# A change to a kernel

A Trainium2 kernel in raw Bass. Each change is traced through the code before it is run; then its result is given, and at the end why.

## The inputs

From the reference program:

~~~python
D_MODEL = 1024
BATCH = 1
SEQ = 512
DEPTH = 2
GRID_W = 64
CTX_LEN = 256
EPS = 1e-6
FOURIER_HEADS = 4
FOURIER_HEAD_DIM = D_MODEL // 8
FOURIER_WIDTH = FOURIER_HEADS * FOURIER_HEAD_DIM
HEAD_DIM = 64
N_Q_HEADS = (D_MODEL // 2) // HEAD_DIM
N_KV_HEADS = 2
GQA_GROUP = N_Q_HEADS // N_KV_HEADS
ATTN_WIDTH = N_Q_HEADS * HEAD_DIM
KV_WIDTH = N_KV_HEADS * HEAD_DIM
Q_END = FOURIER_WIDTH + ATTN_WIDTH
IN_WIDTH = Q_END + 2 * KV_WIDTH
MIX_WIDTH = FOURIER_WIDTH + ATTN_WIDTH
WINDOW = 128
BLOCK = 128
ROPE_THETA = 10000.0
POOL_WINDOWS = (2, 4, 8, 16)
POOL_GROUP = D_MODEL // len(POOL_WINDOWS)
FFN_HIDDEN = ((-(-8 * D_MODEL // 3)) + 255) // 256 * 256
N_EVEN = (DEPTH + 1) // 2
N_ODD = DEPTH // 2
DEPTH_2 = 1
MEM_LEN = 256
NSA_HEADS = 8
NSA_KV_HEADS = 2
NSA_GROUP = NSA_HEADS // NSA_KV_HEADS
SB_HEADS = 8
MIX_WIDTH_2 = (NSA_HEADS + SB_HEADS) * HEAD_DIM
CMP_LEN = 32
CMP_STRIDE = 16
CMP_HIDDEN = 256
SEL_BLOCK = 64
SEL_TOPK = 16
WINDOW_2 = 512
Q_BLOCK = 128
def setup_inputs(seed=0):
    out = dict(first_inputs(seed))
    for name, value in second_inputs(seed + 1).items():
        if name != "x":
            out[name + "_2"] = value
    return out
def setup_inputs(seed=0):
    import zlib
    import numpy as np
    out = dict(_drawn_inputs(seed))
    spreads = {}
    factors = {'ctx': 3.263,
     'norm_mix_g': 3.261,
     'attn_sink': 64.0,
     'nsa_q_norm_2': 8.0,
     'nsa_kc_norm_2': 8.0,
     'nsa_ks_norm_2': 8.0,
     'nsa_kw_norm_2': 8.0,
     'cmp_pos_k_2': 8.0,
     'cmp_pos_v_2': 3.285,
     'mem_x_norm_2': 8.0,
     'mem_kv_norm_2': 8.0,
     'mem_q_norm_2': 8.0,
     'mem_k_norm_2': 8.0,
     'ffn2_norm_2': 3.237}
    for name, (base, spread) in spreads.items():
        noise = np.random.default_rng([zlib.crc32(name.encode()), seed]).standard_normal(out[name].shape)
        drawn = base * np.exp(spread * noise) if base else spread * noise
        out[name] = __import__('jax').numpy.asarray(drawn.astype(out[name].dtype))
    for name, factor in factors.items():
        out[name] = (out[name] * factor).astype(out[name].dtype)
    return out
~~~

## The kernel

This version passes the check below. Parts that the changes do not touch are left out, as marked.

~~~python
from contextlib import ExitStack
import numpy as np
import concourse.bass as bass
from concourse import mybir
ALU = mybir.AluOpType
ACT = mybir.ActivationFunctionType
AXX = mybir.AxisListType.X
F32 = mybir.dt.float32
F32R = mybir.dt.float32r
BF16 = mybir.dt.bfloat16
I32 = mybir.dt.int32
P = 128
T = 512
# ... lines 14 to 19 left out
SLOT = 2048
NEG = -1e30
EPS = 1e-6
# ... lines 23 to 31 left out
CST = {"ident": 0, "ones": 128, "bd": 256, "eps": 384, "one": 385, "freq": 386, "valid": 387, "zero": 388, "half": 389, "pick": 390}
NCST = 394
# ... lines 34 to 50 left out
    def up(self, *keys):
        return self._raise(1, keys)
# ... lines 53 to 58 left out
        self.kind, self.src, self.tag = kind, src, tag
# ... lines 60 to 65 left out
        src = A["ada_w"][layer, k * 256:(k + 1) * 256, j * 1024:(j + 1) * 1024]
# ... lines 67 to 120 left out
def program(nc, A, out, tables):
    ctx = ExitStack()
    with ctx:
        def signal(name):
            return Signal(ctx.enter_context(nc.semaphore(name)), tables.setdefault(name, {}))
        MM, ST, SC, PT, AO = (signal(n) for n in ("pe_product", "pe_statistic", "pe_scores", "pe_turned", "pe_attended"))
        WHI, AX, AE, EX, AF = (signal(n) for n in ("act_weight_hi", "act_split", "act_copied", "act_exp", "act_function"))
        WLO, VX, VE, VS, VA, VF = (signal(n) for n in ("dve_weight_lo", "dve_split", "dve_copied", "dve_softmax",
                                                       "dve_modulation", "dve_result"))
# ... lines 130 to 133 left out
        LAND = {n: signal("landed_" + n) for n in ("consts", "mem", "x", "ctx", "masks", "b1", "kTs", "kcTs", "band", "b2", "w2c",
                                                   "sel", "pos", "ksT", "kwT", "out")}
        def sb(name, shape, dt=F32, stack=ctx):
            return stack.enter_context(nc.sbuf_tensor(name, shape, dt))
# ... lines 138 to 140 left out
        pb = [ps[:, i * 512:(i + 1) * 512] for i in range(8)]
# ... lines 142 to 146 left out
        raw = [sbr(f"raw{i}", [P, SLOT]) for i in range(2)]
        acc = sbr("acc", [P, 1024])
        vec = sbr("vec", [P, NVEC])
        cst = sbr("cst", [P, NCST])
# ... lines 151 to 157 left out
        tmp = [sbr(f"tmp{i}", [P, 512]) for i in range(4)]
        ssum = sbr("ssum", [P, 512])
        sm = sbr("sm", [P, 2, 16])
        hs = sbr("hs", [P, 6, 8])
# ... lines 162 to 167 left out
        part = ExitStack()
# ... lines 169 to 175 left out
        part = ExitStack()
# ... lines 177 to 208 left out
        q2 = sb("q2", [P, 4, T], F32, second)
        ksT = sb("ksT", [P, 2, T], F32, second)
        kwT = sb("kwT", [P, 2, T], F32, second)
# ... lines 212 to 214 left out
        rcol = sb("rcol", [P, 4], F32, second)
        qsT = sb("qsT", [P, 4, T], F32, second)
        ksbT = sb("ksbT", [P, 4, T], F32, second)
        vsb = sb("vsb", [P, 4, T], F32, second)
        kcC = sb("kcC", [P, 2 * NCMP], F32, second)
        vcC = sb("vcC", [32, 256], F32, second)
        hid = sb("hid", [P, 2, 2 * NCMP], F32, second)
        part = ExitStack()
        kcr = sb("kcr", [P, 2, T], F32, part)
        kb = sb("kb", [P, 16, 2 * NCMP], F32, part)
        kbh = sb("kbh", [P, 16, 2 * NCMP], F32R, part)
        kbl = sb("kbl", [P, 16, 2 * NCMP], F32R, part)
# ... lines 227 to 232 stand in the diff
        pt2 = sb("pt2", [P, 2, 4 * T], F32, part)
        part.close()
        second.close()
        part = ExitStack()
        qm = sb("qm", [P, 2, T], F32, part)
        pr3 = sb("pr3", [P, 2, 4, LC], F32, part)
        pt3 = sb("pt3", [P, 2, 2 * T], F32, part)
        oh = sb("oh", [P, 2, T], F32R, part)
# ... lines 241 to 245 left out
        gq8, eh = cf[:, 0:1], hs[:, 5, 0:4]
# ... lines 247 to 249 left out
        ident = cst[:, 0:128]
        def v_(name, c=0, w=1):
            return vec[:, VEC[name][0] + c:VEC[name][0] + c + w]
        def k_(name):
            return cst[:, CST[name]:CST[name] + 1]
# ... lines 255 to 265 left out
        before = {c: chunks[i - 1] for i, c in enumerate(chunks) if i}
# ... lines 267 to 274 left out
        def act_weights(e, u):
            while at["act"] < len(worder) and worder[at["act"]] <= u:
# ... lines 277 to 281 left out
                e.copy(wh[k % 2][:, 0:n], raw[i % 2][:, 0:n]).then_inc(*WHI.up(i))
# ... lines 283 to 288 left out
        def pool_unit(e, i):
            layer, j, k = units[i].tag
            e.wait_ge(*RAW[i % 2][i])
            for kk in range(2):
                w = raw[i % 2][:, kk * 1024:(kk + 1) * 1024]
                col = sc[:, 2 * k + kk, 0:1]
                if 2 * k + kk == 0:
                    e.wait_ge(*MM[("ada", *before[layer, j])])
                    e.tensor_scalar(acc[:, :], w, col, None, ALU.mult).then_inc(*GA.up((i, kk)))
                else:
                    e.tensor_scalar(w, w, col, None, ALU.mult).then_inc(*GA.up(("row", i, kk)))
                    e.wait_ge(*GA["row", i, kk])
                    e.tensor_tensor(acc[:, :], acc[:, :], w, ALU.add).then_inc(
                        *GA.up((i, kk), *([i, ("sum", layer, j, k)] if kk else [])))
        def dve_units(e, u):
            while at["dve"] <= u:
# ... lines 305 to 308 left out
                r = raw[i % 2]
# ... lines 310 to 313 left out
                elif units[i].kind == "ada":
                    layer, j, k = units[i].tag
                    e.wait_ge(*RAW[i % 2][i])
                    for kk in range(2):
                        w = r[:, kk * 1024:(kk + 1) * 1024]
                        col = sc[:, 2 * k + kk, 0:1]
                        if 2 * k + kk == 0:
# ... lines 321 to 323 left out
                            e.tensor_scalar(acc[:, :], w, col, None, ALU.mult).then_inc(*VA.up((i, kk)))
                        else:
                            e.wait_ge(*(VA[i, 0] if kk else rows_summed(max(p for p in range(i) if units[p].kind == "ada"), 1)))
                            e.scalar_tensor_tensor(out=acc[:, :], in0=w, scalar=col, in1=acc[:, :], op0=ALU.mult,
                                                   op1=ALU.add).then_inc(*VA.up((i, kk), *([i, ("sum", layer, j, k)] if kk else [])))
        def dve_quarter(e, i, q):
# ... lines 330 to 333 left out
            m = e.tensor_tensor(wl[s][:, c], raw[i % 2][:, c], wh[s][:, c].bitcast(F32), ALU.subtract)
# ... lines 335 to 364 left out
        def pe_modulation(e, layer, j, bank=7):
# ... lines 366 to 371 left out
        def dve_modulation(e, layer, j, bank=7):
# ... lines 373 to 375 left out
            e.tensor_tensor(ada[layer][:, j * 8:j * 8 + 8], pb[bank][:, 256:512:32], v_("ab1" if layer else "ab0", j * 8, 8),
                            ALU.add).then_inc(*VA.up(("m", layer, j)))
# ... lines 378 to 392 left out
        def pe_proj(e, bank, u, col, src_h, src_l, stage=None, nk=NC, k0=0, start=True, stop=True, n=T, kw=0):
# ... lines 394 to 419 left out
        def pe_sums(e, key, src, heads, n, at=0):
# ... lines 421 to 424 left out
            m.then_inc(*ST.up(("sums", key)))
        def act_root(e, key, i, heads, n, mean, at=0):
            nb = (n + P - 1) // P
            w = P if nb > 1 else n
            e.wait_ge(*ST["sums", key])
            e.activation(hs[0:w, i, 0:nb * heads], pb[7][0:w, at:at + nb * heads], ACT.Sqrt,
                         bias=cst[0:w, CST["eps"]:CST["eps"] + 1], scale=1.0 / mean).then_inc(*AF.up(("root", key)))
        def dve_token_term(e, stage):
            e.wait_ge(*(AF["root", stage] if stage == 3 else ST["sums", stage]))
            e.tensor_scalar(eh, pb[7][:, 0:4], EPS / D, EPS * EPS, ALU.mult, ALU.add).then_inc(*VF.up(("token term", stage)))
        def dve_head_mean(e, key, i, stage):
            e.wait_ge(*ST["sums", key])
            e.wait_ge(*VF["token term", stage])
            e.scalar_tensor_tensor(out=hs[:, i, :].rearrange("p (b h) -> p b h", h=2),
                                   in0=pb[7][:, 8 * i:8 * i + 8].rearrange("p (b h) -> p b h", h=2), scalar=1.0 / 64,
                                   in1=eh.unsqueeze(2).broadcast_to([P, 4, 2]), op0=ALU.mult, op1=ALU.add).then_inc(
                                       *VF.up(("mean", key)))
        def act_head_root(e, key, i):
            e.wait_ge(*VF["mean", key])
            e.activation(hs[:, i, :], hs[:, i, :], ACT.Sqrt).then_inc(*AF.up(("root", key)))
        def act_head_in(e, key, bank, dst, sq):
            e.wait_ge(*MM["in2", key])
            e.activation(tmp[sq][:, :], pb[bank], ACT.Square).then_inc(*AF.up(("square", key)))
            e.copy(dst, pb[bank]).then_inc(*AE.up(("raw", key)))
        def dve_inverse(e, key, i, heads, n):
            nb = (n + P - 1) // P
            w = P if nb > 1 else n
            h = hs[0:w, i, 0:nb * heads]
            e.wait_ge(*AF["root", key])
            e.reciprocal(h, h).then_inc(*VF.up(("inverse", key)))
        def pe_spread(e, key, i, heads, n, bank, o=0):
# ... lines 456 to 462 left out
            m.then_inc(*ST.up(("spread", key)))
        def act_squares(e, key, src, n, ready, tmp_free, ssum_free):
            e.wait_ge(*ready)
            for c in range(NC):
                if c == 0:
                    if ssum_free:
                        e.wait_ge(*ssum_free)
                    e.activation(ssum[:, 0:n], src[:, c, 0:n], ACT.Square).then_inc(*AF.up(("square", key, c)))
                else:
                    if c > 2:
                        e.wait_ge(*VF["square", key, c - 2])
                    elif tmp_free:
                        e.wait_ge(*tmp_free)
                    e.activation(tmp[2 + c % 2][:, 0:n], src[:, c, 0:n], ACT.Square).then_inc(*AF.up(("square", key, c)))
        def dve_squares(e, key, n):
            for c in range(1, NC):
                e.wait_ge(*AF["square", key, c])
                if c > 1:
                    e.wait_ge(*VF["square", key, c - 1])
                e.tensor_tensor(ssum[:, 0:n], ssum[:, 0:n], tmp[2 + c % 2][:, 0:n], ALU.add).then_inc(*VF.up(("square", key, c)))
# ... lines 483 to 490 left out
        def dve_norm(e, key, src, n, factor, shift, dh, dl, bank):
            def scaled(c):
                if c > 2:
                    e.wait_ge(*VX[key, c - 3])
                e.scalar_tensor_tensor(out=tmp[c % 3][:, 0:n], in0=src[:, c, 0:n], scalar=factor(c), in1=pb[bank][:, 0:n],
                                       op0=ALU.mult, op1=ALU.mult).then_inc(*VF.up(("scaled", key, c)))
            e.wait_ge(*ST["spread", key])
# ... lines 498 to 510 left out
        def dve_factors(e, o, g, src, j, key):
            e.scalar_tensor_tensor(out=cf[:, o:o + 8], in0=src[:, j * 8:j * 8 + 8], scalar=1.0, in1=v_(g, 0, 8), op0=ALU.add,
                                   op1=ALU.mult).then_inc(*VF.up(("factors", key)))
        def dve_head_scaled(e, key, src, gain, n, bank=6):
            e.wait_ge(*ST["spread", key])
            e.scalar_tensor_tensor(out=src, in0=src, scalar=gain, in1=pb[bank][:, 0:n], op0=ALU.mult,
                                   op1=ALU.mult).then_inc(*VF.up(("normed", key)))
        def pe_head_spread(e, key, i, n, bank=6):
            e.wait_ge(*VF["inverse", key])
            pe_spread(e, key, i, 2, n, bank)
        def pe_rope(e, key, rot, src, n=T, bank=5):
            e.matmul(pb[bank][:, 0:n], rot, src, start=True, stop=True).then_inc(*ST.up(("rot", key)))
        def dve_rope(e, key, i, src, cos, sin, scale, n=T, bank=5):
            e.wait_ge(*ST["rot", key])
            e.scalar_tensor_tensor(out=tmp[i][:, 0:n], in0=pb[bank][:, 0:n], scalar=scale, in1=sin, op0=ALU.mult,
                                   op1=ALU.mult).then_inc(*VF.up(("rotated", key)))
            e.scalar_tensor_tensor(out=src, in0=src, scalar=scale, in1=cos, op0=ALU.mult, op1=ALU.mult).then_inc(
                *VF.up(("rope a", key)))
            e.wait_ge(*VF["rope a", key])
            e.tensor_tensor(src, src, tmp[i][:, 0:n], ALU.add).then_inc(*VF.up(("rope", key)))
# ... lines 531 to 559 left out
        def dve_max(e, J):
            for g in range(J.heads):
# ... lines 562 to 565 left out
                else:
                    e.tensor_reduce(m, ps[:, o:o + J.width], AXX, ALU.max).then_inc(*VS.up((J.name, "raw max", J.n, g)))
                    e.wait_ge(*VS[J.name, "raw max", J.n, g])
                    e.tensor_scalar(m, m, J.sink[:, g:g + 1], -1.0, ALU.max, ALU.mult).then_inc(
# ... lines 570 to 581 left out
        def dve_scale(e, J):
            nh = J.heads
            rs, es = sm[:, J.par, 4:4 + nh], sm[:, J.par, 8:8 + nh]
            if J.sink is not None:
                e.wait_ge(*EX[J.name, "sink", J.n, nh - 1])
                e.tensor_tensor(rs, rs, es, ALU.add).then_inc(*VS.up((J.name, "sum", J.n)))
# ... lines 588 to 590 left out
            e.reciprocal(rs, rs).then_inc(*VS.up((J.name, "inverse", J.n)))
            e.wait_ge(*VS[J.name, "inverse", J.n])
            if J.gate is not None:
                e.tensor_tensor(rs, rs, J.gate, ALU.mult).then_inc(*VS.up((J.name, "gated", J.n)))
# ... lines 595 to 668 left out
                e.tensor_tensor(ssum[:, :], ssum[:, :], tmp[2 + c % 2][:, :], ALU.add).then_inc(*VF.up(("square", stage, c)))
        def act_split_x(e, key, c, gain, dh=xh):
            e.activation(dh[:, c, :], xT[:, c, :], ACT.Identity, scale=gain).then_inc(*AX.up((key, c)))
        def dve_split_x(e, key, c, gain, dh=xh, dl=xl):
# ... lines 673 to 897 left out
            e.tensor_tensor(x[:, :, 0:256], x[:, :, 0:256], x[:, :, 256:512], ALU.add).then_inc(*VF.up(("sums", n)))
# ... lines 899 to 1123 left out
        GATE_BANK, GATE_COPY = (5, 4), (tmp[3], ssum)
# ... lines 1125 to 1154 left out
        def pe_first_gates(e, f):
# ... lines 1156 to 1176 left out
            m.then_inc(*ST.up(("turned", "shift", f)))
            e.wait_ge(*VF["inverse", stage])
            pe_spread(e, stage, 1, 1, T, 6)
            pe_proj(e, GATE_BANK[1], u, P, *gained[f]).then_inc(*MM.up((f, 1), ("w", u)))
        def pe_pool_sums(e):
# ... lines 1182 to 1184 left out
            m.then_inc(*ST.up(("sums", "pool")))
# ... lines 1186 to 1190 left out
        def dve_shifted(e, f):
            e.wait_ge(*ST["turned", "shift", f])
# ... lines 1193 to 1195 left out
        def pe_ffn(e, f, stage):
            for g in range(NF // 2):
# ... lines 1198 to 1201 left out
                elif g == 0:
# ... lines 1203 to 1206 left out
                    if f == 4:
                        e.wait_ge(*VF["square", "memory", 7])
# ... lines 1209 to 1217 left out
                for cc in range(2):
# ... lines 1219 to 1226 left out
                    if i == 0 and f == 4:
                        e.wait_ge(*VF["inverse", "memory"])
# ... lines 1229 to 1295 left out
        def dve_gate(e, f, i):
# ... lines 1297 to 1302 left out
            src, roots = (GATE_COPY[i][:, :], pb[6]) if f < 3 else (pb[i % 2], rsx)
            e.tensor_tensor(tmp[i % 2][:, :], src, roots, ALU.mult).then_inc(*VF.up(("gate", f, i)))
        def dve_ffn(e, f, coef, each):
            for g in range(NF // 2):
# ... lines 1307 to 1320 left out
                if g == 0 and f == 4:
                    e.wait_ge(*ST["spread", "memory"])
                    e.tensor_copy(rsx, pb[6]).then_inc(*VF.up("roots"))
                    e.wait_ge(*VF["roots"])
# ... lines 1325 to 1327 left out
                for cc in range(2):
# ... lines 1329 to 1335 left out
                    e.tensor_tensor(t, pb[2 + cc], t, ALU.mult).then_inc(*VF.up(("up", f, i)))
# ... lines 1337 to 1360 left out
        def pool_gates(e, f):
            for i in range(NF):
                t = tmp[i % 2][:, :]
                e.wait_ge(*AF["gate", f, i])
                e.tensor_tensor(t, t, rsx, ALU.mult).then_inc(*GP.up(("gate", f, i)))
# ... lines 1366 to 1410 left out
        def pe_pool(e):
# ... lines 1412 to 1417 left out
            e.wait_ge(*VF["square", 1, 7])
# ... lines 1419 to 1429 left out
        def act_pool_square(e, c):
# ... lines 1431 to 1433 left out
            if 2 < c < 6:
                e.wait_ge(*GP["square", "pool", c - 2])
            dst = ssum if c == 0 else tmp[2 + c % 2] if c < 6 else tmp[c - 6]
            e.activation(dst[:, :], xT[:, c, :], ACT.Square).then_inc(*AF.up(("square", "pool", c)))
# ... lines 1438 to 1448 left out
        def dve_pool(e):
            def put(g):
                e.wait_ge(*MM["pool", "mixed", g])
                for b in range(4):
                    m = e.scalar_tensor_tensor(out=mixed[:, b, g * 256:(g + 1) * 256],
                                               in0=pb[ZB[g][b // 2]][:, (b % 2) * 256:(b % 2 + 1) * 256],
                                               scalar=hs[:, 0, b:b + 1], in1=acc[:, g * 256:(g + 1) * 256], op0=ALU.mult,
                                               op1=ALU.add)
                m.then_inc(*VE.up(("pool", g)))
            e.tensor_tensor(cf[:, 40:48], ada[1][:, 16:24], v_("pscale", 0, 8), ALU.mult).then_inc(*VF.up("pool gains"))
            dve_inverse(e, 1, 0, 1, T)
            e.wait_ge(*AE["pool", "shift", 1])
            e.wait_ge(*VF["inverse", 1])
# ... lines 1462 to 1477 left out
        def pool_squares(e, stage, parts, n=NC - 1):
            for c in range(1, n):
                e.wait_ge(*AF["square", stage, c])
                if c > 1:
                    e.wait_ge(*GP["square", stage, c - 1])
                e.tensor_tensor(ssum[:, :], ssum[:, :], parts[c % 2], ALU.add).then_inc(*GP.up(("square", stage, c)))
        def act_both(e, c):
# ... lines 1485 to 1488 left out
            e.activation(dst, xT[:, c, :], ACT.Square, scale=v_("fin", c)).then_inc(*AF.up(("ss2", c)))
            act_split_x(e, "n3", c, cf[:, c:c + 1])
        def dve_both(e, c):
            if c:
# ... lines 1493 to 1495 left out
                e.tensor_tensor(ss2, ss2, tmp[c % 2][:, :], ALU.add).then_inc(*VF.up(("ss2", c)))
            dve_split_x(e, "n3", c, cf[:, c:c + 1])
        def pe_both_sums(e):
            e.wait_ge(*VF["square", 2, 7])
# ... lines 1500 to 1502 left out
            m.then_inc(*ST.up("both sums"))
        def act_both_root(e):
            h, h2 = hs[:, 2, 0:4], hs[:, 2, 4:8]
            e.wait_ge(*ST["both sums"])
            e.activation(h, pb[7][:, 0:4], ACT.Sqrt, bias=k_("eps"), scale=1.0 / D).then_inc(*AF.up("root first"))
            e.wait_ge(*VF["second mean"])
            e.activation(h2, h2, ACT.Sqrt, bias=k_("eps")).then_inc(*AF.up("root second"))
        def dve_both_inverse(e):
            h, h2 = hs[:, 2, 0:4], hs[:, 2, 4:8]
            e.wait_ge(*AF["root first"])
            e.reciprocal(h, h).then_inc(*VF.up("inverse first"))
            e.wait_ge(*VF["inverse first"])
            e.scalar_tensor_tensor(out=h2, in0=pb[7][:, 4:8], scalar=1.0 / D, in1=h, op0=ALU.mult, op1=ALU.mult).then_inc(
                *VF.up("second half mean"))
            e.wait_ge(*VF["second half mean"])
            e.tensor_tensor(h2, h2, h, ALU.mult).then_inc(*VF.up("second mean"))
            e.wait_ge(*AF["root second"])
            e.reciprocal(h2, h2).then_inc(*VF.up("inverse second"))
            e.wait_ge(*VF["inverse second"])
            e.tensor_tensor(h2, h2, h, ALU.mult).then_inc(*VF.up("inverse both"))
        def pe_both_spread(e):
            e.wait_ge(*VF["inverse both"])
            pe_spread(e, "second", 2, 1, T, 6, o=4)
            pe_spread(e, "first", 2, 1, T, 5)
        def dve_both_spread(e):
            e.wait_ge(*ST["spread", "second"])
            e.tensor_copy(rsx, pb[6]).then_inc(*VF.up("both roots"))
            e.wait_ge(*ST["spread", "first"])
            for c in range(NC):
                e.scalar_tensor_tensor(out=xT[:, c, :], in0=xT[:, c, :], scalar=v_("fin", c), in1=pb[5], op0=ALU.mult,
                                       op1=ALU.mult).then_inc(*VF.up(("final", c)))
            e.wait_ge(*VF["both roots"])
        def pe_head_sums(e, key, sq, at, free, n=T):
# ... lines 1536 to 1541 stand in the diff
        def pe_cmp(e, z, k):
            u = of["cmp", z, k]
            hi, lo = halves(u)
            e.wait_ge(*WLO[u])
            if k == 0:
                e.wait_ge(*VX["blocks", z])
            for kk in range(8):
                m = mm3(e, pb[3][0:2 * NCMP, 0:256], kbh[:, 8 * k + kk, :], kbl[:, 8 * k + kk, :], hi[:, kk, :], lo[:, kk, :],
                        k == 0 and kk == 0, k == 1 and kk == 7)
            m.then_inc(*MM.up(("w", u), *([("cmp", z)] if k else [])))
        def pe_cmp_turn(e, z):
            e.wait_ge(*AF["gelu", z])
            for f in range(2):
                m = e.transpose(pb[3][:, f * 64:f * 64 + 2 * NCMP], hidt[0:2 * NCMP, f * P:(f + 1) * P],
                                cst[0:2 * NCMP, 0:2 * NCMP])
            m.then_inc(*ST.up(("turned", "hid", z)))
        def pe_w_in(e):
            u = of["q2", 0]
            e.wait_ge(*WLO[u])
            e.wait_ge(*VF[3, "residual", 5])
            pe_proj2(e, (0, 1), u, xh, xl, "n4", [("in2", "q0"), ("in2", "q1")])
            e.wait_ge(*VF["square", 3, 7])
            pe_sums(e, 3, ssum, 1, T)
# ... lines 1565 to 1576 stand in the diff
                for b in range(4):
                    m = e.matmul(pb[bank][:, b * P:(b + 1) * P], sel[rows33, b * P:(b + 1) * P], src, start=True, stop=True)
                m.then_inc(*ST.up(("angles", z)))
            u = of["q2", 2]
# ... lines 1581 to 1597 stand in the diff
            u = of["ks"]
            e.wait_ge(*WLO[u])
            e.wait_ge(*VF["compressed", 0])
            pe_proj(e, 0, u, 0, xh, xl).then_inc(*MM.up(("in2", "ks")))
# ... lines 1602 to 1625 stand in the diff
                m = mm3(e, pb[0][0:24, :], hi[:, k, P:P + 24], lo[:, k, P:P + 24], xh[:, k, :], xl[:, k, :], k == 0, k == NC - 1)
            m.then_inc(*MM.up(("in2", "gates"), ("w", u)))
            e.wait_ge(*AE["raw", "kw"])
            e.wait_ge(*AE["hid", 0])
            e.wait_ge(*LAND["w2c"]["w2c"])
            for f in range(2):
                m = e.matmul(pb[1][:, 0:2 * NCMP], w2c[:, 0, f, :], hid[:, f, :], start=f == 0, stop=f == 1)
            m.then_inc(*MM.up(("in2", "kc")))
            e.wait_ge(*VE["scaled", "vw"])
            e.wait_ge(*AE["values", "vs"])
            pe_values(e, "vw", tmp[0], T, 4)
            pe_cmp(e, 1, 0)
            e.wait_ge(*VF["rotated", "ks"])
            pe_rope2(e, "kw", kwT[:, 0, :])
            n = 2 * NCMP
            for s, name in enumerate(("sq", "sk")):
                for y in range(2):
                    u = of[name, y]
                    sides = name == "sq" and y == 1
                    if not sides:
                        e.wait_ge(*WLO[u])
                    for cc in range(2):
# ... lines 1648 to 1650 left out
                        if name == "sq" and c == 0:
                            e.wait_ge(*VE["scaled", "gates"])
                        elif name == "sq" and c == 1:
# ... lines 1654 to 1656 left out
                        else:
                            e.wait_ge(*VE["sq", 2 + c])
                        pe_proj(e, cc, u, cc * P, xh, xl).then_inc(*MM.up(("in2", name, c), *([("w", u)] if cc else [])))
                        if name == "sq" and c == 0:
                            pe_head_sums(e, "kc", 0, 0, VF["mean", "kw"], n)
                        elif name == "sq" and c == 1:
                            for b in range(4):
                                m = e.transpose(pb[2][:, b * 24:(b + 1) * 24], tmp[1][0:24, b * P:(b + 1) * P], cst[0:24, 0:24])
                            m.then_inc(*ST.up(("turned", "gates")))
                            e.wait_ge(*VF["normed", "kw"])
                            pe_head_spread(e, "kc", 3, n)
                        elif name == "sq" and c == 2:
                            pe_cmp_turn(e, 1)
                            e.wait_ge(*VF["rotated", "kw"])
                            for j in range(2):
                                pe_rope2(e, ("kc", j), kcC[:, j * NCMP:(j + 1) * NCMP], NCMP, "kc", 5 + 2 * j)
                    if name == "sq" and y == 0:
                        pe_cmp(e, 1, 1)
                    elif name == "sq":
# ... lines 1676 to 1683 left out
            for tb in range(4):
                e.wait_ge(*(AF["sigmoid"], AE["hid", 1], AE["values", "vw"], AE["sv", (0, 0)])[tb])
# ... lines 1686 to 1697 left out
        def act_late_values(e, tb):
            e.wait_ge(*MM["sv", 1, tb])
            e.activation(vsb[:, tb, 256:512], late_values(tb), ACT.Identity, scale=rcol[:, tb:tb + 1]).then_inc(
# ... lines 1701 to 1709 left out
        def act_hid(e, z):
            e.wait_ge(*ST["turned", "hid", z])
            if z:
                e.wait_ge(*MM["in2", "kc"])
            e.copy(hid[:, :, :], pb[3][:, 0:128].rearrange("p (f n) -> p f n", f=2)[:, :, 0:2 * NCMP]).then_inc(
                *AE.up(("hid", z)))
        def act_w_in(e):
            n = 2 * NCMP
            act_ahead(e, of["q2", 0])
            act_head_in(e, "q0", 0, q2[:, 0, :], 0)
            act_head_in(e, "q1", 1, q2[:, 1, :], 1)
# ... lines 1721 to 1745 stand in the diff
            act_hid(e, 0)
            act_ahead(e, of["cmp", 1, 0])
            e.wait_ge(*MM["in2", "kc"])
            e.copy(kcC[:, :], pb[1][:, 0:n]).then_inc(*AE.up("kc"))
            e.wait_ge(*AE["kc"])
            e.wait_ge(*ST["turned", "vw"])
            e.activation(tmp[0][:, 0:n], kcC[:, :], ACT.Square).then_inc(*AF.up(("square", "kc")))
            act_values(e, "vw", pb[4], T, v2w)
            act_ahead(e, of["sq", 0])
            act_root(e, "kc", 3, 2, n, 64)
            e.wait_ge(*ST["turned", "gates"])
            e.activation(gts[:, :, :], pb[2][:, 0:96].rearrange("p (a b) -> p a b", a=4), ACT.Sigmoid).then_inc(*AF.up("sigmoid"))
            act_weight_sides(e, of["sq", 1])
            act_gelu(e, 1)
            act_ahead(e, of["sq", 1])
# ... lines 1761 to 1766 left out
            for tb in range(4):
                e.wait_ge(*MM["sv", 0, tb])
                e.activation(vsb[:, tb, 0:256], pb[2 + tb % 3][:, 0:256], ACT.Identity,
                             scale=rcol[:, tb:tb + 1]).then_inc(*AE.up(("sv", (0, tb))))
# ... lines 1771 to 1773 left out
        def dve_angles(e):
# ... lines 1775 to 1780 left out
            pi = float(np.float32(3.1415925))
# ... lines 1782 to 1784 left out
            step(e.tensor_scalar(ang, ang, cst[rows33, CST["freq"]:CST["freq"] + 1], None, ALU.mult))
            for parts in turns():
                last()
                step(e.tensor_scalar(ni, ang, float(parts[0]), None, ALU.mult))
                last()
                step(e.tensor_copy(nf, ni))
                for p in parts[1:]:
                    last()
                    step(e.scalar_tensor_tensor(out=ang, in0=nf, scalar=-float(p), in1=ang, op0=ALU.mult, op1=ALU.add))
# ... lines 1794 to 1796 left out
            step(e.tensor_scalar(nf, ang, float(np.pi / 2), None, ALU.add))
            last()
            step(e.tensor_scalar(an[rows33, 3, :], nf, pi, float(-2 * np.pi), ALU.is_gt, ALU.mult))
            last()
            step(e.tensor_tensor(nf, nf, an[rows33, 3, :], ALU.add))
            last()
            e.tensor_scalar(nf, nf, pi, -pi, ALU.min, ALU.max).then_inc(*VF.up("angles"))
        def dve_compressed(e, z, key):
            e.wait_ge(*MM["in2", key])
            e.tensor_tensor(kcr[:, z, :], pb[z], rsm[:, :], ALU.mult).then_inc(*VF.up(("compressed", z)))
        def dve_blocks(e, z):
            e.wait_ge(*VF["compressed", z])
            for j in range(2):
                rows = slice(j * 64, (j + 1) * 64)
                for par in range(2):
                    for half in range(2):
# ... lines 1813 to 1816 left out
                        m = e.tensor_tensor(dst, src[:, par], pe, ALU.add)
# ... lines 1818 to 1823 left out
        def dve_stick_in(e, name, c):
            e.wait_ge(*MM["in2", name, c])
            if name == "sq":
                e.scalar_tensor_tensor(out=qsT[:, c, :], in0=pb[c % 2], scalar=0.125, in1=rsm[:, :], op0=ALU.mult,
                                       op1=ALU.mult).then_inc(*VE.up((name, c)))
            else:
                e.tensor_tensor(ksbT[:, c, :], pb[c % 2], rsm[:, :], ALU.mult).then_inc(*VE.up((name, c)))
        def dve_scaled(e, key, dst, src, factor, free):
            e.wait_ge(*MM["in2", key])
            e.wait_ge(*free)
            e.tensor_tensor(dst, src, factor, ALU.mult).then_inc(*VE.up(("scaled", key)))
        def dve_w_in(e):
# ... lines 1836 to 1888 stand in the diff
            dve_inverse(e, "kc", 3, 2, n)
            dve_stick_in(e, "sq", 0)
            dve_head_scaled(e, "kc", kcC[:, :], v_("gkc"), n)
            dve_stick_in(e, "sq", 1)
            dve_weight_sides(e, of["sq", 1])
            dve_ahead(e, of["sq", 1])
            for j in range(2):
                dve_rope(e, ("kc", j), 2 + j, kcC[:, j * NCMP:(j + 1) * NCMP], C2[:, 31:T:16], S2[:, 31:T:16], 1.0, NCMP, 5 + 2 * j)
            dve_stick_in(e, "sq", 2)
            dve_stick_in(e, "sq", 3)
# ... lines 1899 to 1904 left out
        def pool_positions(e):
            e.wait_ge(*ST["both sums"])
# ... lines 1907 to 1911 left out
        def pool_w_in(e):
# ... lines 1913 to 1915 left out
            e.wait_ge(*ST["angles", 1])
# ... lines 1917 to 1920 left out
            for key, dst in (("ks", ksT), ("kw", kwT)):
# ... lines 1922 to 1924 left out
        def nsa_jobs():
            jobs, k = [], 0
            for i in range(4):
                for j in range(2):
                    for br in range(3):
                        def scores(g, i=i, j=j, br=br):
                            h = 4 * j + g
                            r = slice((h % 2) * 64, (h % 2) * 64 + 64)
                            q = q2[r, h // 2, i * P:(i + 1) * P]
                            if br == 0:
                                return [(q, kcC[r, j * NCMP:(j + 1) * NCMP], 0, NCMP)]
                            kk = (ksT if br == 1 else kwT)[r, 0 if h % 2 == j else 1, :]
# ... lines 1937 to 1996 left out
        def act_stick_logs(e, n):
            e.wait_ge(*EX["abs", n])
            e.activation(ze[n % 2], ze[n % 2], ACT.Exp, scale=-1.0).then_inc(*EX.up(("small", n)))
            e.wait_ge(*EX["small", n])
            e.activation(ze[n % 2], ze[n % 2], ACT.Ln, bias=k_("one")).then_inc(*EX.up(("log", n)))
        def dve_stick_logs(e, n):
# ... lines 2003 to 2010 left out
            e.scalar_tensor_tensor(out=zs[par], in0=stick_scores(n), scalar=0.0, in1=ze[par], op0=ALU.max, op1=ALU.add).then_inc(
# ... lines 2012 to 2016 left out
            if i == 3:
                e.tensor_tensor(u[:, :, P:2 * P], z[:, :, 2 * P:3 * P], z[:, :, 3 * P:4 * P], ALU.add).then_inc(
                    *VS.up(("stick", "later", n)))
                e.wait_ge(*VS["stick", "later", n])
                e.tensor_tensor(u[:, :, 0:P], z[:, :, P:2 * P], u[:, :, P:2 * P], ALU.add).then_inc(*VS.up(*last))
            else:
                e.tensor_tensor(u[:, :, 0:P], z[:, :, 2 * P:3 * P], z[:, :, 3 * P:4 * P], ALU.add).then_inc(*VS.up(*last))
        def pe_stick_sums(e, n):
            par = n % 2
            e.wait_ge(*VS["stick", "sums", n])
# ... lines 2027 to 2081 left out
        def pe_second_attention(e):
            e.wait_ge(*LAND["ksT"]["ksT"])
            e.wait_ge(*LAND["kwT"]["kwT"])
# ... lines 2085 to 2173 left out
        def pe_memory(e):
# ... lines 2175 to 2177 left out
            e.wait_ge(*VF["square", "out2", 7])
# ... lines 2179 to 2181 left out
            pe_proj(e, 3, u, P, nh, nl, nk=4, k0=4, kw=4, start=False).then_inc(*MM.up(("in2", "qm1"), ("w", u)))
# ... lines 2183 to 2185 left out
            e.wait_ge(*VF["normed", "qm0"])
# ... lines 2187 to 2214 left out
        def act_memory(e):
# ... lines 2216 to 2232 left out
            for c in range(NC):
# ... lines 2234 to 2237 left out
                if c > 2:
                    e.wait_ge(*GP["square", "memory", c - 2])
                dst = tmp[2 + c % 2] if c else ssum
                e.activation(dst[:, :], xT[:, c, :], ACT.Square).then_inc(*AF.up(("square", "memory", c)))
        def dve_memory(e):
            e.tensor_scalar(gq8, v_("gmq"), 0.125, None, ALU.mult).then_inc(*VF.up("gain"))
# ... lines 2244 to 2247 left out
            e.wait_ge(*AE["raw", "qm0"])
# ... lines 2249 to 2275 left out
            e.tensor_tensor(ssum[:, :], ssum[:, :], tmp[3][:, :], ALU.add).then_inc(*VF.up(("square", "memory", 7)))
# ... lines 2277 to 2379 left out
def constants():
    f = np.float32
    r = np.arange(P)
    cst = np.zeros((P, NCST), f)
# ... lines 2384 to 2391 left out
    cst[:32, CST["freq"]] = np.tile(freq, 4)
# ... lines 2393 to 2482 left out
~~~

## The check

Each version is built for the chip and then run in the instruction-level simulator with its race detector on. The run must end, and the outputs must be finite and agree with the reference within bounds. A version can fail by a data race, a semaphore race, a deadlock, NaN or inf, wrong values, a read of memory that it has not written, or a refusal by the build. The simulator fills memory that was never written with NaN and refuses most reads of bytes that still belong to an earlier tile.

## Change 1, to the kernel above

~~~diff
--- before.py
+++ after.py
@@ -227,6 +227,7 @@
         rsm = sb("rsm", [P, T], F32, part)
         sel = sb("sel", [P, T], F32, part)
         hidt = sb("hidt", [P, 256], F32, part)
+        eht = sb("eht", [P, T], F32, part)
         part.close()
         part = ExitStack()
         pr2 = sb("pr2", [P, 2, 4, T], F32, part)
@@ -1536,6 +1537,24 @@
             e.wait_ge(*free)
             e.wait_ge(*AF["square", key])
             pe_sums(e, key, tmp[sq], 2, n, at)
+        def pe_head_totals(e, key, sq, bank):
+            e.wait_ge(*AF["square", key])
+            e.matmul(pb[bank], cst[:, CST["bd"]:CST["bd"] + P], tmp[sq][:, :], start=True, stop=True).then_inc(
+                *ST.up(("sums", key)))
+        def dve_head_totals(e, key, sq, bank):
+            e.wait_ge(*ST["sums", key])
+            e.scalar_tensor_tensor(out=tmp[sq][:, :], in0=pb[bank], scalar=1.0 / 64, in1=eht[:, :], op0=ALU.mult,
+                                   op1=ALU.add).then_inc(*VF.up(("mean", key)))
+        def act_head_totals(e, key, sq):
+            e.wait_ge(*VF["mean", key])
+            e.activation(tmp[sq][:, :], tmp[sq][:, :], ACT.Sqrt).then_inc(*AF.up(("root", key)))
+        def dve_head_factors(e, key, sq, src, gain):
+            e.wait_ge(*AF["root", key])
+            e.reciprocal(tmp[sq][:, :], tmp[sq][:, :]).then_inc(*VF.up(("inverse", key)))
+            e.wait_ge(*VF["inverse", key])
+            e.wait_ge(*AE["raw", key])
+            e.scalar_tensor_tensor(out=src, in0=src, scalar=gain, in1=tmp[sq][:, :], op0=ALU.mult, op1=ALU.mult).then_inc(
+                *VF.up(("normed", key)))
         def pe_rope2(e, key, src, n=T, normed=None, bank=5):
             e.wait_ge(*VF["normed", normed or key])
             pe_rope(e, key, b2("rot"), src, n, bank)
@@ -1565,12 +1584,9 @@
             u = of["q2", 1]
             e.wait_ge(*WLO[u])
             pe_proj(e, 2, u, 0, xh, xl).then_inc(*MM.up(("in2", "q2")))
-            pe_head_sums(e, "q0", 0, 8, VF["token term", 3])
-            pe_head_sums(e, "q1", 1, 16, VF["token term", 3])
             pe_proj(e, 3, u, P, xh, xl).then_inc(*MM.up(("in2", "q3"), ("w", u)))
-            e.wait_ge(*VF["inverse", 3])
+            e.wait_ge(*AF["root", 3])
             pe_spread(e, 3, 0, 1, T, 6)
-            pe_head_sums(e, "q2", 2, 24, VF["mean", "q1"])
             e.wait_ge(*LAND["sel"]["sel"])
             for z, src, bank in ((0, ang, 4), (1, nf, 5)):
                 e.wait_ge(*AF["sin", z])
@@ -1581,17 +1597,16 @@
             e.wait_ge(*WLO[u])
             e.wait_ge(*AE["raw", "q0"])
             pe_proj(e, 0, u, 0, xh, xl).then_inc(*MM.up(("in2", "kc raw")))
-            pe_head_sums(e, "q3", 3, 32, VF["mean", "q2"])
-            e.wait_ge(*VF["roots in"])
-            pe_head_spread(e, "q0", 1, T, 6)
+            e.wait_ge(*AF["token terms"])
+            pe_head_totals(e, "q0", 0, 6)
             e.wait_ge(*AE["angles", 0])
-            pe_head_spread(e, "q1", 2, T, 4)
+            pe_head_totals(e, "q1", 1, 4)
             e.wait_ge(*AE["raw", "q1"])
             pe_proj(e, 1, u, P, xh, xl).then_inc(*MM.up(("in2", "vc raw"), ("w", u)))
             e.wait_ge(*AE["angles", 1])
-            pe_head_spread(e, "q2", 3, T, 5)
+            pe_head_totals(e, "q2", 2, 5)
             e.wait_ge(*AE["raw", "q2"])
-            pe_head_spread(e, "q3", 4, T, 2)
+            pe_head_totals(e, "q3", 3, 2)
             e.wait_ge(*LAND["b2"]["b2"])
             pe_rope2(e, "q0", q2[:, 0, :], bank=6)
             pe_rope2(e, "q1", q2[:, 1, :], bank=4)
@@ -1602,24 +1617,24 @@
             pe_rope2(e, "q2", q2[:, 2, :], bank=5)
             pe_rope2(e, "q3", q2[:, 3, :], bank=7)
             pe_proj(e, 2, u, P, xh, xl).then_inc(*MM.up(("in2", "vs"), ("w", u)))
-            pe_head_sums(e, "ks", 0, 8, VF["rotated", "q3"])
+            e.wait_ge(*VF["rotated", "q3"])
+            pe_head_totals(e, "ks", 0, 6)
             e.wait_ge(*AE["raw", "q3"])
             pe_cmp(e, 0, 0)
             e.wait_ge(*VE["scaled", "vs"])
             pe_values(e, "vs", tmp[1], T, 4)
-            pe_head_spread(e, "ks", 1, T, 6)
             u = of["kw"]
             e.wait_ge(*WLO[u])
             e.wait_ge(*VF["compressed", 1])
             pe_proj(e, 1, u, 0, xh, xl).then_inc(*MM.up(("in2", "kw"), ("w", u)))
             pe_rope2(e, "ks", ksT[:, 0, :])
             pe_cmp(e, 0, 1)
-            pe_head_sums(e, "kw", 1, 16, VF["mean", "ks"])
+            e.wait_ge(*VF["mean", "ks"])
+            pe_head_totals(e, "kw", 1, 6)
             u = of["vw"]
             e.wait_ge(*WLO[u])
             pe_proj(e, 2, u, 0, xh, xl).then_inc(*MM.up(("in2", "vw")))
             pe_cmp_turn(e, 0)
-            pe_head_spread(e, "kw", 2, T, 6)
             e.wait_ge(*AE["raw", "ks"])
             hi, lo = halves(u)
             for k in range(NC):
@@ -1721,25 +1736,27 @@
             act_root(e, 3, 0, 1, T, D)
             act_ahead(e, of["q2", 1])
             act_head_in(e, "q2", 2, q2[:, 2, :], 2)
-            act_head_root(e, "q0", 1)
-            act_head_root(e, "q1", 2)
+            e.wait_ge(*VF["roots in"])
+            e.activation(eht[:, :], pb[6], ACT.Square, scale=float(np.sqrt(EPS))).then_inc(*AF.up("token terms"))
             act_head_in(e, "q3", 3, q2[:, 3, :], 3)
-            act_head_root(e, "q2", 3)
             for z, dst, bank in ((0, S2, 4), (1, C2, 5)):
                 e.wait_ge(*ST["angles", z])
                 e.copy(dst[:, :], pb[bank]).then_inc(*AE.up(("angles", z)))
             act_ahead(e, of["q2", 2])
-            act_head_root(e, "q3", 4)
+            for c in range(4):
+                act_head_totals(e, f"q{c}", c)
             act_blocks(e, 0)
             act_ahead(e, of["ks"])
+            e.wait_ge(*VF["normed", "q0"])
             act_head_in(e, "ks", 0, ksT[:, 0, :], 0)
-            act_head_root(e, "ks", 1)
+            act_head_totals(e, "ks", 0)
             act_ahead(e, of["cmp", 0, 0])
             act_values(e, "vs", pb[4], T, v2s)
             act_ahead(e, of["kw"])
+            e.wait_ge(*VF["normed", "q1"])
             act_head_in(e, "kw", 1, kwT[:, 0, :], 1)
             act_ahead(e, of["cmp", 0, 1])
-            act_head_root(e, "kw", 2)
+            act_head_totals(e, "kw", 1)
             act_blocks(e, 1)
             act_gelu(e, 0)
             act_ahead(e, of["vw"])
@@ -1836,53 +1853,43 @@
             n = 2 * NCMP
             gq = v_("gq")
             dve_ahead(e, of["q2", 0])
-            dve_token_term(e, 3)
-            dve_inverse(e, 3, 0, 1, T)
-            e.wait_ge(*VF["inverse", 3])
-            e.tensor_copy(rcol[:, :], hs[:, 0, 0:4]).then_inc(*VF.up("root columns"))
             dve_ahead(e, of["q2", 1])
-            e.wait_ge(*ST["sums", "q1"])
-            for c in range(2):
-                dve_head_mean(e, f"q{c}", 1 + c, 3)
-            for c in range(2):
-                dve_inverse(e, f"q{c}", 1 + c, 2, T)
             e.wait_ge(*ST["spread", 3])
-            e.tensor_copy(rsm[:, :], pb[6]).then_inc(*VF.up("roots in"))
-            dve_head_mean(e, "q2", 3, 3)
-            dve_inverse(e, "q2", 3, 2, T)
+            e.reciprocal(rsm[:, :], pb[6]).then_inc(*VF.up("roots in"))
+            e.reciprocal(rcol[:, :], hs[:, 0, 0:4]).then_inc(*VF.up("root columns"))
             dve_ahead(e, of["q2", 2])
             dve_compressed(e, 0, "kc raw")
-            dve_head_mean(e, "q3", 4, 3)
-            dve_head_scaled(e, "q0", q2[:, 0, :], gq, T, 6)
-            dve_inverse(e, "q3", 4, 2, T)
-            dve_head_scaled(e, "q1", q2[:, 1, :], gq, T, 4)
+            dve_head_totals(e, "q0", 0, 6)
+            dve_head_totals(e, "q1", 1, 4)
             dve_blocks(e, 0)
+            for c in range(2):
+                dve_head_factors(e, f"q{c}", c, q2[:, c, :], gq)
             dve_compressed(e, 1, "vc raw")
+            dve_head_totals(e, "q2", 2, 5)
+            dve_head_totals(e, "q3", 3, 2)
+            for c in range(2, 4):
+                dve_head_factors(e, f"q{c}", c, q2[:, c, :], gq)
             dve_blocks_low(e, 0)
-            dve_head_scaled(e, "q2", q2[:, 2, :], gq, T, 5)
-            dve_head_scaled(e, "q3", q2[:, 3, :], gq, T, 2)
             e.wait_ge(*AE["angles", 1])
             dve_rope(e, "q0", 2, q2[:, 0, :], C2, S2, 0.125, bank=6)
             dve_ahead(e, of["ks"])
             dve_rope(e, "q1", 3, q2[:, 1, :], C2, S2, 0.125, bank=4)
             dve_rope(e, "q2", 2, q2[:, 2, :], C2, S2, 0.125, bank=5)
             dve_rope(e, "q3", 3, q2[:, 3, :], C2, S2, 0.125, bank=7)
-            dve_scaled(e, "vs", tmp[1][:, :], pb[2], rsm[:, :], ST["sums", "q1"])
-            dve_head_mean(e, "ks", 1, 3)
-            dve_inverse(e, "ks", 1, 2, T)
+            dve_scaled(e, "vs", tmp[1][:, :], pb[2], rsm[:, :], VF["normed", "q1"])
+            dve_head_totals(e, "ks", 0, 6)
             dve_ahead(e, of["cmp", 0, 0])
-            dve_head_scaled(e, "ks", ksT[:, 0, :], v_("gks"), T)
+            dve_head_factors(e, "ks", 0, ksT[:, 0, :], v_("gks"))
             dve_ahead(e, of["kw"])
             dve_blocks(e, 1)
             dve_ahead(e, of["cmp", 0, 1])
             dve_rope(e, "ks", 2, ksT[:, 0, :], C2, S2, 1.0)
-            dve_head_mean(e, "kw", 2, 3)
-            dve_inverse(e, "kw", 2, 2, T)
+            dve_head_totals(e, "kw", 1, 6)
             dve_blocks_low(e, 1)
             dve_ahead(e, of["vw"])
-            dve_scaled(e, "vw", tmp[0][:, :], pb[2], rsm[:, :], ST["sums", "ks"])
-            dve_head_scaled(e, "kw", kwT[:, 0, :], v_("gkw"), T)
-            dve_scaled(e, "gates", tmp[1][0:24, :], pb[0][0:24, :], rsm[0:24, :], ST["sums", "kw"])
+            dve_scaled(e, "vw", tmp[0][:, :], pb[2], rsm[:, :], VF["normed", "ks"])
+            dve_head_factors(e, "kw", 1, kwT[:, 0, :], v_("gkw"))
+            dve_scaled(e, "gates", tmp[1][0:24, :], pb[0][0:24, :], rsm[0:24, :], VF["normed", "kw"])
             dve_ahead(e, of["cmp", 1, 0])
             dve_rope(e, "kw", 3, kwT[:, 0, :], C2, S2, 1.0)
             dve_ahead(e, of["sq", 0])
~~~

### Trace

1. Hunks in order.
 - `eht [P, T]` F32 is added at the end of the stack holding `kcr`, `kb`, `kbh`, `kbl`, `rsm`, `sel`, `hidt`.
 - Four helpers are added: block-diagonal matmul into `pb[bank]`, DVE mean plus `eht` into `tmp[sq]`, ACT Sqrt in place, DVE reciprocal and scaling.
 - PE: head sums in bank 7 and head spreads are replaced by totals in banks 6, 4, 5, 2, then 6 and 6. The wait before spread 3 becomes `AF["root", 3]`.
 - ACT: head roots go, `eht` is written from `pb[6]`, and waits on `normed` q0 and q1 are added.
 - DVE: token term, means and inverses on `hs` go. `rsm` and `rcol` become reciprocals, and the `free` waits become `normed` counts.

2. Space. With NCMP = 31 (as `31:T:16` gives), the stack held 4096 + 3·3968 + 2048 + 2048 + 1024 = 21120 bytes per partition, now 23168. The next stack on the same base holds `pr2` 16384 and `pt2` 16384, which is 32768. The peak does not move. `eht` now shares bytes with `pt2`. Its last read is the `mean kw` instruction, and ACT waits for that count in `act_head_totals(e, "kw", 1)` long before attention. Earlier tenants of those bytes are in lines left out.

3. Is the mathematics the same? `act_root` leaves r = sqrt(ms + eps) in `hs[:, 0, 0:4]`. Spread 3 now carries r, so `rsm` = 1/r and `rcol` = 1/r, as before. `eht` = (sqrt(EPS)·r)² = EPS·ms + EPS², which equals the removed `pb[7]·EPS/D + EPS·EPS`. The matmul of `bd` (columns 256..383, width 128) by squares gives per-head sums already spread on the head's partitions. The 1/64 is applied once. The entries of `bd` are in lines left out; its name and width fit a block of ones. The arithmetic agrees.

4. Bank 6. Spread 3 is read by the DVE reciprocal (`roots in`), then ACT waits `VF["roots in"]` and reads it, so the two reads never overlap. PE waits `AF["token terms"]` before totals q0. DVE reads for `mean q0`. `pe_rope2 q0` waits `normed q0`, a later VF count. Totals ks waits `VF["rotated", "q3"]`, beyond `rotated q0`. Totals kw waits `VF["mean", "ks"]`. The kc spread waits `normed kw`. Every turnover is guarded.

5. Other banks.
 - Bank 4: angles 0 are copied, PE waits `AE["angles", 0]`, writes totals q1; rope q1 follows `normed q1`; `pe_values vs` follows `rotated q3`.
 - Bank 5: `AE["angles", 1]`, totals q2, rope q2 after `normed q2`.
 - Bank 2: `AE["raw", "q2"]` covers the ACT square too, since the copy is later on the same queue. Totals q3 follow. The vs projection comes after rope q3, hence after `normed q3` and `mean q3`.
 - Bank 7: sums 3 are read only by `act_root`; rope q3 writes it after PE has waited `AF["root", 3]`. kc sums wait `mean kw`, past `rotated q3`.
 No bank collision is left.

6. Does DVE read `eht` without a wait? `dve_head_totals` waits `ST["sums", "q0"]`. The PE matmul behind it waited `AF["token terms"]`, so the ACT write is complete. Later keys follow.

7. Does `dve_compressed(e, 0, ...)` read `rsm` stale? The vector page of the Trainium skill warns that a same-engine read-after-write needs a semaphore. The removed `dve_head_mean q2`/`dve_inverse q2` pair used to supply one by way of ACT. Now the wait is `MM["in2", "kc raw"]`. PE issued that projection after `WLO[of["q2", 2]]`, which does not cover the `rsm` write; but `dve_ahead(e, of["q2", 2])`, placed after the `rsm` and `rcol` writes on DVE, waits for weights that ACT splits in `act_ahead(e, of["q2", 2])`, after its wait on `VF["roots in"]`. The queue is strict FIFO, and `put` in `dve_pool` signals four operations by the last one. This chain through ACT covers it; the body of `dve_ahead` is left out.

8. `rcol` reads `hs[:, 0, 0:4]`: DVE has waited `ST["spread", 3]`, behind `AF["root", 3]`. Nothing inverts that column in place any more. ACT's first `rcol` read comes after many higher VF counts.

9. Buffer `tmp[0]`: ACT squares q0, PE reads, DVE writes after `ST sums`, ACT Sqrt after `mean`, DVE reciprocal after `root`, scaling after `inverse`. ks squares wait `normed q0`. `vw` waits `normed ks`. `tmp[1]`: q1, then vs after `normed q1`, then kw squares after `MM["in2", "kw"]`, which PE issued after the vs transposes; matmuls complete in order. Gates wait `normed kw`.

10. `tmp[2]` and `tmp[3]`: `dve_rope q0` writes `tmp[2]` with no named wait on `normed q2`, which reads it. Is that an unordered overwrite? Between them `dve_head_factors q3` waits `VF["inverse", "q3"]`, a count after `normed q2`, so the read is complete. For `tmp[3]`, rope q0 waits `rope a q0`, past `normed q3`, before rope q1 writes it. Both close.

11. Deadlock, first part. ACT waits `roots in` before q3's square. PE reaches spread 3 after projection q3, which needs only `WLO` of `q2, 1`; both engines prepare that earlier. Spread 3 needs `root 3`, which is before that wait on ACT. ACT then copies angles, runs `act_ahead(q2, 2)`, which DVE's `dve_ahead` needs, and PE's `WLO` for ks follows; its `WLO` for `q2, 2` comes earlier. ACT sqrt q2 waits `mean q2`, behind `compressed 1` and `factors q0, q1` on DVE; those need ACT roots q0, q1, earlier on ACT. PE totals need no factor. It moves on.

12. Deadlock, second part. `act_blocks(0)` follows the roots and `dve_blocks(0)` is already done. `ahead ks` on DVE follows rope q0, which needs only PE rope q0. The ks projection runs on PE after ropes q0 and q1. ACT `mean ks` needs totals ks, behind `rotated q3`; DVE gets there with no further ACT step except `ahead ks`. `cmp 0 0`, `kw`, `cmp 0 1` run in the same order on ACT and DVE. Totals kw come after `cmp 0 1`, whose weights ACT prepares before it waits `mean kw`. `act_ahead(e, of["vw"])` follows `gelu 0`, which needs only `cmp 0`. No cycle.

13. Removed keys: `token term 3` and `inverse 3` are no longer raised for stage 3. Printed waits on them are gone: `pe_first_gates` uses its own `stage`. `VF["mean", "kw"]`, `VF["normed", "kw"]` and `VF["mean", "ks"]` are still raised. Other waiters would be in lines left out.

14. Legality: DVE's new operations take one PSUM tensor each, ACT reads PSUM F32, and the matmul writes 512 F32 columns, one bank. Nothing is refused.

15. Weighing. No printed line shows a fault. The riskiest new access is the `rsm` read in `dve_compressed`, closed by ACT's wait on `VF["roots in"]` ahead of the weights that `dve_ahead(e, of["q2", 2])` waits for, and next the `tmp[2]` overwrite, closed by `VF["inverse", "q3"]`. The residual risk lies in earlier tenants of the `eht` bytes and unseen waiters. The forecast is a pass.

Verdict before the run: it passes the check (chance of passing: 84 in 100).

### Result

The version passed the check. It also gave the right result on a Trainium2 chip.

## Why change 1 passed

A near version failed with a data race:

~~~text
RaceCondition: Single-core race (core 0)
WRITE(tmp1) without proper synchronization with prior op READ(tmp1) which is DVE instruction #918, but this WRITE is only synchronized with DVE instructions through #917.
Prior Instruction I-4904 : DVE TensorScalarPtr wait:S[act_copied]>=65 out=[dt.float32@kwT_set:[[1024, 128], [1, 512]]] in=[dt.float32@kwT_set:[[1024, 128], [1, 512]], dt.float32@vec_set+203:[[278, 128], [1, 1]], dt.float32@tmp1_set:[[512, 128], [1, 512]]] op0=AluOpType.mult reverse0=False op1=AluOpType.mult reverse1=False apply_transpose=False is_tensor_scalar_addr=False is_scalar_tensor_tensor=True is_tensor_tensor_scan=False negate_second_output=False  update:S[dve_result]++1
[cut]
~~~

From that version to this one:

~~~diff
--- before.py
+++ after.py
@@ -1877,5 +1877,5 @@
             dve_rope(e, "q2", 2, q2[:, 2, :], C2, S2, 0.125, bank=5)
             dve_rope(e, "q3", 3, q2[:, 3, :], C2, S2, 0.125, bank=7)
-            dve_scaled(e, "vs", tmp[1][:, :], pb[2], rsm[:, :], ST["sums", "q1"])
+            dve_scaled(e, "vs", tmp[1][:, :], pb[2], rsm[:, :], VF["normed", "q1"])
             dve_head_totals(e, "ks", 0, 6)
             dve_ahead(e, of["cmp", 0, 0])
@@ -1888,7 +1888,7 @@
             dve_blocks_low(e, 1)
             dve_ahead(e, of["vw"])
-            dve_scaled(e, "vw", tmp[0][:, :], pb[2], rsm[:, :], ST["sums", "ks"])
+            dve_scaled(e, "vw", tmp[0][:, :], pb[2], rsm[:, :], VF["normed", "ks"])
             dve_head_factors(e, "kw", 1, kwT[:, 0, :], v_("gkw"))
-            dve_scaled(e, "gates", tmp[1][0:24, :], pb[0][0:24, :], rsm[0:24, :], ST["sums", "kw"])
+            dve_scaled(e, "gates", tmp[1][0:24, :], pb[0][0:24, :], rsm[0:24, :], VF["normed", "kw"])
             dve_ahead(e, of["cmp", 1, 0])
             dve_rope(e, "kw", 3, kwT[:, 0, :], C2, S2, 1.0)
~~~

The easiest place to break is the reuse of `tmp[1]` and `tmp[0]` as staging for vs, vw and the gates. Before the change DVE did not read the head squares in these buffers: PE alone read them for the sums, so a wait on `ST["sums", ...]` freed them. Now `dve_head_factors` reads `tmp[sq]` as the last operand of the scaling that raises `VF["normed", key]`, and DVE itself overwrites the buffer afterwards. The line that keeps this right for the gates is `dve_scaled(e, "gates", tmp[1][0:24, :], ..., VF["normed", "kw"])`, which directly follows `dve_head_factors(e, "kw", 1, ...)`.

The near version waited on `ST["sums", "kw"]` there. Its message names the prior read: a DVE instruction with `kwT` as output, `kwT`, `vec` and `tmp1` as inputs, updating `dve_result`. That is the kw scaling. The message does not print the unsynchronised write, but of the three lines that differ only the gates line writes `tmp[1]` after the kw scaling; it was ordered only through #917, one short of #918. A PE count from before the factors says nothing about that read.

The rule comes from the message: program order on DVE does not order a write after a read; a wait on the reader's count does.

The trace in hindsight. The forecast was right. Step 9 decided it, with "Gates wait `normed kw`"; that and "`vw` waits `normed ks`" are two of the three waits that differ from the near version. It did not single them out: step 15 ranked the `rsm` read and the `tmp[2]` overwrite as riskiest, while the near version's fault was in `tmp[1]`. Step 14 overstates one point: both operations of `dve_head_factors` and the `rcol` reciprocal read no PSUM tensor, so "one PSUM tensor each" should be "at most one"; legality is not affected. Step 7 rested on the body of `dve_ahead`, which is left out; step 2 on earlier tenants of the `eht` bytes, step 3 on the entries of `bd`, step 13 on unseen waiters. The pass settles these for the simulator, and the chip result was right too.

To carry over. When a change makes DVE itself the last reader of a scratch buffer that another engine used to release, check that each later DVE write of it comes behind an explicit drain or a DVE wait that covers that new last read (on its count or a later DVE count, directly or through a chain by way of another engine), not just behind a wait on the old reader's.
